# A change to a kernel

A Trainium2 kernel in Tile. Each change is traced through the code before it is run; then its result is given, and at the end why.

## The reference

~~~python
import jax, jax.numpy as jnp
from jax import lax
import numpy as np
D_MODEL = 1024
BATCH = 1
SEQ = 2048
DEPTH = 1
N_MIXERS = 2
MLSTM_HEADS = 4
MLSTM_DK = 128
MLSTM_DV = D_MODEL // MLSTM_HEADS
MLSTM_CHUNK = 128
QK_WIDTH = MLSTM_HEADS * MLSTM_DK
V_WIDTH = MLSTM_HEADS * MLSTM_DV
N_GATE_COLS = 4 * MLSTM_HEADS
MLSTM_IN_WIDTH = 2 * QK_WIDTH + 2 * V_WIDTH + N_GATE_COLS
FORGET_BIAS = 3.0
POOL_WINDOWS = (2, 4, 8, 16)
POOL_GROUPS = len(POOL_WINDOWS)
POOL_GROUP_WIDTH = D_MODEL // POOL_GROUPS
D_FF = 4 * D_MODEL
PLE_DIM = 256
N_MLSTM_LAYERS = (DEPTH + N_MIXERS - 1) // N_MIXERS
N_POOL_LAYERS = DEPTH // N_MIXERS
EPS = 1e-6
kernel_name = 'hybrid_mlstm_pool_encoder'
def rmsnorm(x, gain):
    x32 = x.astype(jnp.float32)
    y = x32 * lax.rsqrt(jnp.mean(jnp.square(x32), axis=-1, keepdims=True) + EPS)
    return (y * gain.astype(jnp.float32)).astype(x.dtype)
def mlstm_scan(q, k, v, i_pre, f_pre):
    B, H, S, DK = q.shape
    DV = v.shape[-1]
    L = MLSTM_CHUNK
    NC = S // L
    def chunks(t):
        return jnp.moveaxis(t.reshape((B, H, NC, L) + t.shape[3:]), 2, 0)
    qc, kc, vc = chunks(q), chunks(k), chunks(v)
    ic = chunks(i_pre)
    bc = jnp.cumsum(chunks(jax.nn.log_sigmoid(f_pre)), axis=-1)
    lower = jnp.tril(jnp.ones((L, L), dtype=bool))
    def step(carry, xs):
        C, n, m = carry
        q_, k_, v_, i_, b_ = xs
        b_last = b_[..., -1]
        log_d = jnp.where(lower, b_[..., :, None] - b_[..., None, :] + i_[..., None, :], -jnp.inf)
        log_inter = b_ + m[..., None]
        m_t = jnp.maximum(log_inter, jnp.max(log_d, axis=-1))
        d = jnp.exp(log_d - m_t[..., None])
        inter = jnp.exp(log_inter - m_t)
        s = jnp.einsum('bhtd,bhsd->bhts', q_, k_) * d
        num = jnp.einsum('bhts,bhsv->bhtv', s, v_) + inter[..., None] * jnp.einsum('bhtd,bhvd->bhtv', q_, C)
        den = jnp.sum(s, axis=-1) + inter * jnp.einsum('bhtd,bhd->bht', q_, n)
        h = num / jnp.maximum(jnp.abs(den), jnp.exp(-m_t))[..., None]
        log_w = b_last[..., None] - b_ + i_
        m_new = jnp.maximum(b_last + m, jnp.max(log_w, axis=-1))
        w = jnp.exp(log_w - m_new[..., None])
        decay = jnp.exp(b_last + m - m_new)
        C = decay[..., None, None] * C + jnp.einsum('bhsv,bhsd->bhvd', w[..., None] * v_, k_)
        n = decay[..., None] * n + jnp.einsum('bhs,bhsd->bhd', w, k_)
        return (C, n, m_new), h
    init = (jnp.zeros((B, H, DV, DK), jnp.float32),
            jnp.zeros((B, H, DK), jnp.float32),
            jnp.zeros((B, H), jnp.float32))
    _, hs = lax.scan(step, init, (qc, kc, vc, ic, bc))
    return jnp.moveaxis(hs, 0, 2).reshape(B, H, S, DV)
def mlstm_mixer(xn, w_in, b_gates, head_norm, w_out):
    B, S, _ = xn.shape
    u = xn @ w_in
    q, k, v, o, g = jnp.split(u, [QK_WIDTH, 2 * QK_WIDTH, 2 * QK_WIDTH + V_WIDTH,
                                  2 * QK_WIDTH + 2 * V_WIDTH], axis=-1)
    q = q.reshape(B, S, MLSTM_HEADS, MLSTM_DK).transpose(0, 2, 1, 3).astype(jnp.float32)
    k = (k.reshape(B, S, MLSTM_HEADS, MLSTM_DK).transpose(0, 2, 1, 3).astype(jnp.float32)
         * (MLSTM_DK ** -0.5))
    v = v.reshape(B, S, MLSTM_HEADS, MLSTM_DV).transpose(0, 2, 1, 3).astype(jnp.float32)
    g = g.reshape(B, S, 4, MLSTM_HEADS).astype(jnp.float32) + b_gates.astype(jnp.float32)
    g = g.transpose(2, 0, 3, 1)
    h_fwd = mlstm_scan(q, k, v, g[0], g[1])
    flip = lambda t: jnp.flip(t, axis=2)
    h_bwd = flip(mlstm_scan(flip(q), flip(k), flip(v), flip(g[2]), flip(g[3])))
    h = (h_fwd + h_bwd).transpose(0, 2, 1, 3)
    h = h * lax.rsqrt(jnp.mean(jnp.square(h), axis=-1, keepdims=True) + EPS)
    h = h * head_norm.astype(jnp.float32).reshape(MLSTM_HEADS, MLSTM_DV)
    h = h.reshape(B, S, V_WIDTH) * jax.nn.sigmoid(o.astype(jnp.float32))
    return h.astype(xn.dtype) @ w_out
def pool_mixer(xn, w_in, w_grp, scale, w_out):
    B, S, D = xn.shape
    u = (xn @ w_in).astype(jnp.float32)
    cs = jnp.concatenate([jnp.zeros((B, 1, D), jnp.float32), jnp.cumsum(u, axis=1)], axis=1)
    t = jnp.arange(S)
    pooled = []
    for gi, win in enumerate(POOL_WINDOWS):
        c0, c1 = gi * POOL_GROUP_WIDTH, (gi + 1) * POOL_GROUP_WIDTH
        lo = jnp.clip(t - win // 2, 0, S)
        hi = jnp.clip(t + win - win // 2, 0, S)
        csg = cs[:, :, c0:c1]
        mean = (csg[:, hi] - csg[:, lo]) / (hi - lo).astype(jnp.float32)[None, :, None]
        pooled.append(mean)
    y = jnp.concatenate(pooled, axis=-1) - u
    y = jnp.einsum('bsgc,gcd->bsgd', y.reshape(B, S, POOL_GROUPS, POOL_GROUP_WIDTH),
                   w_grp.astype(jnp.float32)).reshape(B, S, D)
    y = y * scale.astype(jnp.float32)
    return y.astype(xn.dtype) @ w_out
def sqrelu_mlp(xn, w1, w2):
    return jnp.square(jax.nn.relu(xn @ w1)) @ w2
def setup_inputs(seed: int = 0) -> dict:
    key = jax.random.key(seed)
    ks = jax.random.split(key, 24)
    def nrm(k, shape, fan_in):
        return jax.random.normal(k, shape, jnp.float32) * (fan_in ** -0.5)
    def gain(k, shape):
        return 1.0 + 0.05 * jax.random.normal(k, shape, jnp.float32)
    nA, nB = N_MLSTM_LAYERS, N_POOL_LAYERS
    gate_base = jnp.array([0.0, FORGET_BIAS, 0.0, FORGET_BIAS], jnp.float32)[None, :, None]
    return {
        'x': jax.random.normal(ks[0], (BATCH, SEQ, D_MODEL), jnp.float32),
        'p': jax.random.normal(ks[1], (DEPTH, BATCH, SEQ, PLE_DIM), jnp.float32),
        'norm_mix': gain(ks[2], (DEPTH, D_MODEL)),
        'norm_mlp': gain(ks[3], (DEPTH, D_MODEL)),
        'norm_ple': gain(ks[4], (DEPTH, D_MODEL)),
        'norm_final': gain(ks[5], (D_MODEL,)),
        'mlstm_w_in': nrm(ks[6], (nA, D_MODEL, MLSTM_IN_WIDTH), D_MODEL),
        'mlstm_b_gates': gate_base + 0.1 * jax.random.normal(ks[7], (nA, 4, MLSTM_HEADS), jnp.float32),
        'mlstm_head_norm': gain(ks[8], (nA, V_WIDTH)),
        'mlstm_w_out': nrm(ks[9], (nA, V_WIDTH, D_MODEL), V_WIDTH),
        'pool_w_in': nrm(ks[10], (nB, D_MODEL, D_MODEL), D_MODEL),
        'pool_w_grp': nrm(ks[11], (nB, POOL_GROUPS, POOL_GROUP_WIDTH, POOL_GROUP_WIDTH), POOL_GROUP_WIDTH),
        'pool_scale': gain(ks[12], (nB, D_MODEL)),
        'pool_w_out': nrm(ks[13], (nB, D_MODEL, D_MODEL), D_MODEL),
        'mlp_w1': nrm(ks[14], (DEPTH, D_MODEL, D_FF), D_MODEL),
        'mlp_w2': nrm(ks[15], (DEPTH, D_FF, D_MODEL), D_FF),
        'ple_w': nrm(ks[16], (DEPTH, PLE_DIM, D_MODEL), PLE_DIM),
        'ple_gate_w': nrm(ks[17], (DEPTH, D_MODEL, D_MODEL), D_MODEL),
        'ple_gate_b': 0.02 * jax.random.normal(ks[18], (DEPTH, D_MODEL), jnp.float32),
    }
def reference(x, p, norm_mix, norm_mlp, norm_ple, norm_final,
              mlstm_w_in, mlstm_b_gates, mlstm_head_norm, mlstm_w_out,
              pool_w_in, pool_w_grp, pool_scale, pool_w_out,
              mlp_w1, mlp_w2, ple_w, ple_gate_w, ple_gate_b):
    h = x
    for i in range(DEPTH):
        xn = rmsnorm(h, norm_mix[i])
        j = i // N_MIXERS
        if i % N_MIXERS == 0:
            mix = mlstm_mixer(xn, mlstm_w_in[j], mlstm_b_gates[j], mlstm_head_norm[j], mlstm_w_out[j])
        else:
            mix = pool_mixer(xn, pool_w_in[j], pool_w_grp[j], pool_scale[j], pool_w_out[j])
        h = h + mix
        h = h + sqrelu_mlp(rmsnorm(h, norm_mlp[i]), mlp_w1[i], mlp_w2[i])
        gate = jax.nn.sigmoid((rmsnorm(h, norm_ple[i]) @ ple_gate_w[i] + ple_gate_b[i]).astype(jnp.float32))
        h = h + (gate * (p[i] @ ple_w[i]).astype(jnp.float32)).astype(h.dtype)
    return rmsnorm(h, norm_final)
_drawn_inputs = setup_inputs
def setup_inputs(seed=0):
    import zlib
    import numpy as np
    out = dict(_drawn_inputs(seed))
    spreads = {}
    factors = {'norm_ple': 23.113, 'ple_gate_b': 57.812}
    for name, (base, spread) in spreads.items():
        noise = np.random.default_rng([zlib.crc32(name.encode()), seed]).standard_normal(out[name].shape)
        drawn = base * np.exp(spread * noise) if base else spread * noise
        out[name] = __import__('jax').numpy.asarray(drawn.astype(out[name].dtype))
    for name, factor in factors.items():
        out[name] = (out[name] * factor).astype(out[name].dtype)
    return out
~~~

## The kernel

This version passes the check below. Parts that the changes do not touch are left out, as marked.

~~~python
from contextlib import ExitStack
import concourse.bass as bass
import concourse.tile as tile
from concourse import mybir
from concourse.masks import make_identity
from concourse._compat import with_exitstack
F32 = mybir.dt.float32
F32R = mybir.dt.float32r
AF = mybir.ActivationFunctionType
ALU = mybir.AluOpType
AX = mybir.AxisListType
PSUM = bass.MemoryType.PSUM
DRAM = bass.MemoryType.DRAM
P = 128
S = 2048
D = 1024
KD = D // P
NC = S // P
H = 4
# ... lines 20 to 29 left out
QC, KC, VC, OC, GC = 0, 512, 1024, 2048, 3072
# ... lines 31 to 50 left out
):
# ... lines 52 to 57 left out
    sb = ctx.enter_context(tc.tile_pool(name="sb", bufs=1))
    def ps_mm(name):
        return psm.tile([P, 512], F32, tag="mm", bufs=4, name=name)
    def ps_tr(name):
        return psm.tile([P, 512], F32, tag="tr", bufs=3, name=name)
    def ps_s(name):
        return psm.tile([P, 512], F32, tag="s", bufs=1, name=name)
    def Ht(name, shape, dt=F32):
        return sb.tile(shape, dt, tag="H", bufs=NH, name=name)
    def Ot(name, shape, dt=F32):
        return sb.tile(shape, dt, tag="O", bufs=NO, name=name)
    def St(name, shape, dt=F32):
        return sb.tile(shape, dt, tag="S", bufs=6, name=name)
# ... lines 71 to 111 left out
    kq_d = dram.tile([NC, P, 2, H, P], F32, name="kq_d")
    kt_d = dram.tile([NC * P, 4, P], F32, name="kt_d")
    g_d = dram.tile([NC, 16, P], F32, name="g_d")
    v_d = dram.tile([NC, P, D], F32, name="v_d")
    og_d = dram.tile([NC, P, KD, P], F32, name="og_d")
    cb_d = dram.tile([NC, P, H, DVX], F32, name="cb_d")
    h1_d = dram.tile([NC, P, D], F32, name="h1_d")
    nm_d = dram.tile([NC, 2, H, P], F32, name="nm_d")
    in_d = dram.tile([NC, 2, H, P], F32, name="in_d")
# ... lines 121 to 129 left out
    def split(hi, lo, src, eng=None):
        A.copy(hi, src)
        (eng or V).tensor_tensor(lo, src, hi.bitcast(F32), op=ALU.subtract)
# ... lines 133 to 145 left out
    def mm3(ps, lh, ll, rh, rl, first, last, **kw):
        TE.matmul(ps, lh, rh, start=first, stop=False, **kw)
        TE.matmul(ps, lh, rl, start=False, stop=False, **kw)
        TE.matmul(ps, ll, rh, start=False, stop=last, **kw)
    class Weight:
# ... lines 151 to 153 left out
        def dma(self):
            self.st = Ht("wst", self.shape)
            at = 0
            for src in self.srcs:
                n = src.shape[-1]
                SP.dma_start(self.st[..., at:at + n], src)
                at += n
        def prep(self, eng=None):
            self.hi = Ht("whi", self.shape, F32R)
            self.lo = Ht("wlo", self.shape, F32R)
            split(self.hi, self.lo, self.st, eng)
            self.st = None
    def cols_w(w, c0, n=P):
        return Weight(w[:, c0:c0 + n].rearrange("(k p) n -> p k n", p=P), [P, KD, n])
    def rows_w(w, r0):
        return Weight(w[r0:r0 + P, :], [P, D])
    class Job:
        def __init__(self, groups, weights=(), side=()):
            self.groups, self.weights, self.side = groups, list(weights), list(side)
            self.ready = False
            self.at = [[] for _ in self.groups]
    def run(jobs):
        def dma(i):
            if i < len(jobs):
                for w in jobs[i].weights:
                    w.dma()
        for i, j in enumerate(jobs):
            if i == 0 and j.ready:
                dma(1)
            elif i == 0:
                dma(0)
                for w in j.weights:
                    w.prep()
                dma(1)
            dma(i + 2)
            nxt = [w.prep for w in jobs[i + 1].weights] if i + 1 < len(jobs) else []
            if any(j.at):
                for i, g in enumerate(j.groups):
                    for f in j.at[i] + (nxt if i == 0 else []) + [g]:
                        f()
            else:
                weave(j.groups, nxt + j.side)
    class Prep:
# ... lines 197 to 202 left out
        def dma(self):
            if self.raw is None:
                self.raw = []
                for j in range(4):
                    t = Ot("raw", [P, D])
                    SP.dma_start(t, self.load(j))
                    self.raw.append(t)
        def square(self, j):
            if j == 0:
                self.ss, self.xs = small("ss"), []
            xs = Ht("xs", [P, D])
            A.activation(xs, self.raw[j], AF.Square, scale=1.0 / 32.0, accum_out=self.ss[:, j:j + 1])
            self.xs.append(xs)
# ... lines 216 to 223 left out
        def tr(self, k):
            pt = ps_tr("pt")
# ... lines 226 to 232 left out
        def dma1(self, j):
            self.raw = self.raw or []
            t = Ot("raw", [P, D])
            SP.dma_start(t, self.load(j))
            self.raw.append(t)
        def norm1(self, j):
            ss = small("ss1")
            xs = Ht("xs", [P, D])
# ... lines 241 to 244 left out
        def tr1(self, j):
            pts = []
            if self.hi[0] is None:
                for k in range(0, KD, 2):
                    hl = [Ht("xT", [P, 2, 512], F32R) for _ in range(2)]
                    for i in range(2):
                        self.hi[k + i], self.lo[k + i] = hl[0][:, i], hl[1][:, i]
                    self.pair.append(hl)
            for g4 in range(2):
                pt = ps_tr("pt")
                for i in range(4):
                    k = g4 * 4 + i
                    TE.transpose(pt[:, i * P:(i + 1) * P], self.xs1[:, k * P:(k + 1) * P], ident)
                pts.append(pt)
            sl = slice(j * P, (j + 1) * P)
            for i in range(2):
                for g4 in range(2):
                    hi, lo = self.pair[g4 * 2 + i]
                    A.copy(hi[:, :, sl], pts[g4][:, i * 256:(i + 1) * 256].rearrange("p (k t) -> p k t", t=P))
                for g4 in range(2):
                    hi, lo = self.pair[g4 * 2 + i]
                    V.tensor_tensor(lo[:, :, sl], pts[g4][:, i * 256:(i + 1) * 256].rearrange("p (k t) -> p k t", t=P),
                                    hi[:, :, sl].bitcast(F32), op=ALU.subtract)
        def steps(self):
            return [self.dma, self.norm] + [lambda k=k: self.tr(k) for k in range(KD)]
    def shuffle(dst, m, srcs, tile_=Ht):
        y = tile_("y", [P, 8, 4, 32])
        for j in range(4):
            V.transpose(y[:, :, j, :], srcs[j].rearrange("p (b i) -> p b i", i=32))
        for q in range(4):
            G.dma_start(dst[8 * m:8 * m + 8, :, q].rearrange("b i e -> i b e"),
                        y[32 * q:32 * q + 32].rearrange("i b j t -> i b (j t)"))
    def shuffled(src, m, tile_=Ht):
        z = tile_("z", [P, 2, 512])
        SP.dma_start(z, src[8 * m:8 * m + 8].rearrange("(k b) i q e -> (b i) k (q e)", b=4))
        return z
    def by_tile(z):
        return z.rearrange("p (q j t) -> p j q t", q=4, j=4)
    def by_quad(d, t):
        q = t % 4
        return d[t - q:t - q + 4, 32 * q:32 * q + 32]
    class Early(Prep):
        order = staticmethod(by_tile)
        rows = staticmethod(lambda d, t: by_quad(d, t))
        def __init__(self, load, gain, name):
            super().__init__(load, gain)
            self.d = dram.tile([32, 32, 4, P], F32, name=name)
            self.z = [None] * 4
        def norm(self):
            ss = small("sse4")
            junk = Ht("junk", [P, D])
            for j in range(4):
                A.activation(junk, self.raw[j], AF.Square, scale=1.0 / 32.0, accum_out=ss[:, j:j + 1])
            r = rstd(ss[:, :4], 4)
            for j in range(4):
                V.tensor_scalar_mul(self.raw[j], self.raw[j], r[:, j:j + 1])
        def put(self, m):
            shuffle(self.d, m, [t[:, m * 256:(m + 1) * 256] for t in self.raw])
            if m == 3:
                self.raw = None
        def get(self, m):
            self.z[m] = shuffled(self.d, m)
        def tr(self, k):
            t = Ht("xT", [P, 2, 512], F32R)
            g = self.gain[:, k:k + 1]
            z = self.z[k // 2][:, k % 2]
            A.activation(t[:, 0], z, AF.Copy, scale=g)
            V.scalar_tensor_tensor(t[:, 1], z, g, t[:, 0].bitcast(F32), op0=ALU.mult, op1=ALU.subtract)
            self.hi[k], self.lo[k] = t[:, 0], t[:, 1]
        def early(self):
            return [self.dma, self.norm] + [lambda m=m: self.put(m) for m in range(4)]
        def gets(self):
            return [lambda m=m: self.get(m) for m in range(4)]
        def trs(self):
            return [lambda k=k: self.tr(k) for k in range(KD)]
    gcol = const.tile([P, P], F32, name="gcol")
    wcol = const.tile([P, P], F32, name="wcol")
# ... lines 322 to 330 stand in the diff
        return f
    def as_(like, t):
        return t.rearrange("p c (q t) -> p c q t", q=4) if len(like.shape) == 4 else t
    kty = {}
    def k_shuffle(t, h, c0):
        for m in range(2):
            if h == 0:
                kty[c0, m] = Ht("y", [P, 8, H, 32])
            y = kty[c0, m]
            V.transpose(y[:, :, h, :], t[:, 2 * m:2 * m + 2].rearrange("p c (b i) -> p (c b) i", i=32))
            if h == H - 1:
                for a in range(4):
                    (G if c0 >= 8 else SP).dma_start(kt_d[(c0 + 2 * m) * P:(c0 + 2 * m + 2) * P, a].rearrange("(b i) e -> i b e", i=32),
                                y[32 * a:32 * a + 32].rearrange("i b h j -> i b (h j)"))
                del kty[c0, m]
    def kq_evac(qk, h):
        def f(ps, c0):
            t = St("ev", [P, 4, P])
            tv = as_(ps, t)
            if qk == 0:
                A.activation(tv, ps, AF.Copy, scale=DK ** -0.5)
            else:
                V.tensor_copy(tv, ps)
            SP.dma_start(kq_d[c0:c0 + 4, :, qk, h, :].rearrange("c p t -> p c t"), t)
            if qk == 0:
                k_shuffle(t, h, c0)
        return f
    def o_evac(j):
        def f(ps, c0):
            t = St("ev", [P, 4, P])
            act(as_(ps, t), ps, AF.Sigmoid)
# ... lines 362 to 370 stand in the diff
            def f():
                ps = ps_mm("psv")[:, :n + 16 * gate]
                pr = prs[tt // 4]
                sl = slice((tt % 4) * P, (tt % 4 + 1) * P)
                if blk == 1 and c0 == 0 and tt == 0:
                    for k in range(KD):
                        for xk in (pr.hi, pr.lo):
                            TE.matmul(ps, xk[k][:, sl], ws[k // nk].hi[:, k % nk], start=k == 0 and xk is pr.hi, stop=False)
                    for k in range(KD):
                        TE.matmul(ps, pr.hi[k][:, sl], ws[k // nk].lo[:, k % nk], start=False, stop=k == KD - 1)
                else:
                    for k in range(KD):
                        w = ws[k // nk]
                        mm3(ps, pr.hi[k][:, sl], pr.lo[k][:, sl], w.hi[:, k % nk], w.lo[:, k % nk],
                            k == 0, k == KD - 1)
                t = St("ev", [P, 512])[:, :n]
                (A.copy if tt % 2 else V.tensor_copy)(t, ps[:, :n])
                SP.dma_start(pr.rows(v_d, blk * 8 + tt)[..., c0:c0 + n], t)
                if gate:
                    if tt == 0:
                        gt[blk] = sb.tile([P, 8, 16], F32, tag="gt", name="gt")
                    V.tensor_copy(gt[blk][:, tt], ps[:, n:])
            return f
        return [group(tt) for tt in range(8)]
    def w_rows(k0, k1, c0, n):
        return w_in[k0 * P:k1 * P, c0:c0 + n].rearrange("(k p) n -> p k n", p=P)
    def v_jobs(prs, blk):
        wa = [Weight(w_rows(k, k + 2, VC, 512), [P, 2, 512]) for k in range(0, KD, 2)]
        wb = [Weight(w_rows(k, k + 4, VC + 512, 256), [P, 4, 256]) for k in range(0, KD, 4)]
        wc = [Weight([w_rows(k, min(k + 3, KD), c0, n) for c0, n in ((VC + 768, 256), (GC, 16))],
                     [P, min(3, KD - k), 272]) for k in range(0, KD, 3)]
        b, c = v_groups(prs, blk, 512, 256, wb, 4), v_groups(prs, blk, 768, 256, wc, 3)
        return Job(v_groups(prs, blk, 0, 512, wa, 2), wa), Job(c + b, wc + wb)
    def gate_rows(blk):
        pt = ps_tr("ptg")[:, :P]
        TE.transpose(pt, gt[blk].rearrange("p c g -> p (c g)"), ident)
        t = sb.tile([P, P], F32, tag="gr", name="gr")
        V.tensor_copy(t, pt)
        for c in range(8):
            d = g_d[blk * 8:blk * 8 + 8]
            if blk == 1:
                SP.dma_start(d[c], t[c * 16:c * 16 + 16])
            else:
                q = c % 4
                SP.dma_start(d[c - q:c - q + 4, :, 32 * q:32 * q + 32].rearrange("c g t -> g c t"),
                             t[c * 16:c * 16 + 16].rearrange("g (c t) -> g c t", c=4))
    gate_rc = {}
    def gate_prep():
        ga = Ht("ga", [P, 8, P])
        gb_ = Ht("gb", [P, 8, P])
        z = lambda i: (ga if i < 8 else gb_)[:, i % 8, :]
        sm = sb.tile([P, 16], F32, tag="gsm", name="sm")
        bi, bf = sm[:, 0:1], sm[:, 1:2]
        for d in range(2):
            for gi in range(2):
                SP.dma_start(
                    sm[64 * d:64 * d + 64, gi:gi + 1],
                    b_gates[0, 2 * d + gi].unsqueeze(1).broadcast_to([H, NC]).unsqueeze(2))
                SP.dma_start(z(4 + gi)[64 * d:64 * d + 64, :],
                             g_d[:, (2 * d + gi) * 4:(2 * d + gi) * 4 + 4].rearrange("c h t -> h c t"))
        I, F = z(4), z(5)
        V.tensor_scalar_add(I, I, bi)
        V.tensor_scalar_add(F, F, bf)
        na, e, u, ln, dn, ru = z(0), z(1), z(2), z(3), z(6), z(7)
        V.scalar_tensor_tensor(na, F, -1.0, F, op0=ALU.mult, op1=ALU.min)
        act(e, na, AF.Exp)
        V.tensor_scalar_add(u, e, 1.0)
        act(ln, u, AF.Ln)
        V.scalar_tensor_tensor(dn, u, -1.0, e, op0=ALU.add, op1=ALU.subtract)
        V.reciprocal(ru, u)
        V.tensor_tensor(dn, dn, ru, op=ALU.mult)
# ... lines 442 to 447 left out
        for o_, l_, n_ in zip(dirs(b), dirs(lf), dirs(ones)):
# ... lines 449 to 472 left out
        for (o_, g_, i_) in zip(dirs(M), dirs(g), (m0[0:64], m0[64:128])):
# ... lines 474 to 491 left out
    def gate_cols():
        g, w, em = (gate_rc[nm] for nm in ("g", "w", "em"))
        pt = ps_tr("ptg")
# ... lines 495 to 498 left out
    def cols(t, d, c):
        return t.rearrange("p (d h c) -> p d h c", d=2, h=H)[:, d, :, c]
    def kt_load(c):
        t = St("kt", [P, 4, H, 32])
        SP.dma_start(t, kt_d[c * P:(c + 1) * P].rearrange("p a (h j) -> p a h j", h=H))
        return t
    def wk_of(kt, d, c):
        wk = Ht("wk", [P, 2, H, P], F32R)
        hi, lo = wk[:, 0].rearrange("p h (a j) -> p h a j", a=4), wk[:, 1].rearrange("p h (a j) -> p h a j", a=4)
        w = cols(wcol, d, c)
        for h in range(H):
            A.activation(hi[:, h], kt[:, :, h], AF.Copy, scale=w[:, h:h + 1])
        for h in range(H):
            V.scalar_tensor_tensor(lo[:, h], kt[:, :, h], w[:, h:h + 1], hi[:, h].bitcast(F32), op0=ALU.mult, op1=ALU.subtract)
        return wk
    def v_load(c):
        t = Ht("vst", [P, D])
        SP.dma_start(t, v_d[c])
        return t.rearrange("p (h v) -> p h v", h=H)
    def v_split(t, eng=None):
        r = [Ht("vh", [P, H, DVX], F32R), Ht("vl", [P, H, DVX], F32R)]
# ... lines 520 to 522 left out
        split(r[0][:, :, 0:DV], r[1][:, :, 0:DV], t, eng)
        return r
    def state_update(C, wk, vx, d, c):
        Cn = Ht("Cn", [P, H, DVX])
        for h in range(H):
            pu = (ps_tr if d == 1 and h % 2 else ps_mm)("pu")[:, :DVX]
# ... lines 529 to 535 left out
    def state_split(C, eng=None):
        r = [Ht("Chi", [P, H, DVX], F32R), Ht("Clo", [P, H, DVX], F32R)]
        split(r[0], r[1], C, eng)
# ... lines 539 to 554 left out
    class Chunk:
# ... lines 556 to 558 left out
        def dma(self):
            c = self.c
            self.kq = Ht("kq", [P, 2, H, P])
            SP.dma_start(self.kq, kq_d[c])
            self.mb = Ht("mb", [P, 2, H, P])
            SP.dma_start(self.mb, nm_d[c].partition_broadcast(P))
            self.ib = Ht("ib", [P, 2, H, P])
            SP.dma_start(self.ib, in_d[c].partition_broadcast(P))
        def dma1(self):
# ... lines 568 to 570 left out
            if c < NC - 1:
                self.cs = Ht("cst", [P, H, DVX])
                SP.dma_start(self.cs, cb_d[c])
        def split_v(self):
# ... lines 575 to 577 left out
        def dma2(self):
# ... lines 579 to 581 left out
            self.xt = Ot("xt", [P, D])
            SP.dma_start(self.xt, x[c * P:(c + 1) * P, :])
        def scores(self):
            self.pS = ps_s("pS")
            for h in range(H):
                TE.matmul(self.pS[:, h * P:(h + 1) * P], self.kq[:, 0, h], self.kq[:, 1, h], start=True, stop=True)
        def pre(self):
# ... lines 589 to 591 left out
            for d in range(2):
                for h in range(H):
# ... lines 594 to 598 left out
        def weights(self):
            self.pT = [Ht("pTh", [P, 2, H, P], F32R), Ht("pTl", [P, 2, H, P], F32R)]
            for d in range(2):
                V.tensor_tensor(self.mb[:, d], self.pS.rearrange("p (h t) -> p h t", h=H), self.mb[:, d], op=ALU.mult)
# ... lines 603 to 606 left out
        def q_split(self):
            self.qs = [Ht("qsh", [P, 2, H, P], F32R), Ht("qsl", [P, 2, H, P], F32R)]
            split(self.qs[0], self.qs[1], self.ib, G)
# ... lines 610 to 612 left out
        def nums(self, d):
            C = Chunk.Cs if d == 0 else self.cb
            self.nt[d] = Ht("nt", [P, H, DVE])
            for h in range(H):
                pn = ps_mm("pn")[:, :DVX]
# ... lines 618 to 621 left out
        def state(self):
            if self.c < NC - 1:
                Chunk.Cf = state_update(Chunk.Cf, self.wk, self.vx, 0, self.c)
                Chunk.Cs = [Ht("Chi", [P, H, DVX], F32R), Ht("Clo", [P, H, DVX], F32R)]
# ... lines 626 to 629 left out
        def norm(self):
            c, nt = self.c, self.nt
            rd = small("rd")
            for d in range(2):
                den = nt[d][:, :, DV]
                r = rd[:, d * H:(d + 1) * H]
# ... lines 636 to 639 left out
            jk = Ht("jk", [P, H, DV])
            for h in range(H):
                a, b = nt[0][:, h, 0:DV], nt[1][:, h, 0:DV]
                A.activation(a, a, AF.Copy, scale=rd[:, h:h + 1])
                V.scalar_tensor_tensor(a, b, rd[:, H + h:H + h + 1], a, op0=ALU.mult, op1=ALU.add)
                A.activation(jk[:, h], a, AF.Square, scale=1.0 / 16.0, accum_out=ss[:, h:h + 1])
            self.ss, self.hr = ss, jk
        def norm_end(self):
            rh = rstd(self.ss[:, :H], H)
            jk, nt = self.hr, self.nt
            for h in range(H):
                A.activation(jk[:, h], nt[0][:, h, 0:DV], AF.Copy, scale=rh[:, h:h + 1])
        def transposes(self):
# ... lines 653 to 655 left out
            for g4 in range(2):
                pt = ps_tr("pth")
# ... lines 658 to 662 left out
                split(self.hi[:, ks], self.lo[:, ks], self.og[:, ks], V)
        def out(self, n):
            ps = ps_mm("pso")
            sl = slice(n * 512, (n + 1) * 512)
            for k in range(KD):
                mm3(ps, self.hi[:, k], self.lo[:, k], wo[k].hi[:, sl], wo[k].lo[:, sl], k == 0, k == KD - 1)
            V.tensor_tensor(self.xt[:, sl], ps, self.xt[:, sl], op=ALU.add)
# ... lines 670 to 672 left out
    NQ = S // 256
# ... lines 674 to 679 left out
    def products(A_, B_, n, after):
        ps = [None] * 3
        def product(i, an, bn, bk):
            def f():
                first = ps[bk] is None
                if first:
                    ps[bk] = (ps_mm, ps_mm, ps_tr)[bk]("p" + "abc"[bk])
                for k in range(n):
                    ah, al = A_.get(an, k)
                    bh, bl = B_.get(bn, k)
                    mm3(ps[bk], ah, al, bh, bl, first and k == 0, k == n - 1, skip_group_check=not first)
                after(i, ps[bk])
# ... lines 692 to 701 left out
    class Left:
        def __init__(self, n):
            self.n, self.ops = n, {}
        def preps(self, eng, eng2=None):
# ... lines 706 to 721 left out
            def op(names, src, cut):
                def f():
                    t = src()
                    hl = hi_lo(t.shape)
                    split(hl[0], hl[1], t)
# ... lines 727 to 737 left out
    class Left1(Left):
# ... lines 739 to 741 left out
        def dma(self):
            self.r = []
            for j in range(2):
                t = Ot("wst", [P, 4, 256])
                SP.dma_start(t, w1[j * 512:j * 512 + 512, self.f * 256:self.f * 256 + 256].rearrange("(k p) n -> p k n", p=P))
                self.r.append(t)
    class Left2(Left):
        def __init__(self, q, p0, n):
            super().__init__(n)
            self.q, self.p0 = q, p0
        def dma(self):
            n, p0 = self.n, self.p0
            if n > 2:
                self.r = []
                for c in range(2):
                    t = Ht("hst", [P, n, 256])
                    SP.dma_start(t, hid_d[self.q, :, c, p0:p0 + n])
                    self.r.append(t)
            else:
                t = Ht("hst", [P, 2, n, 256])
                self.r = [t[:, 0], t[:, 1]]
                SP.dma_start(t, hid_d[self.q, :, :, p0:p0 + n])
    class Right2:
        def __init__(self, p):
            self.p, self.ops = p, {}
        def dma(self):
            self.r = []
            for j in range(2):
                t = Ht("wst", [P, 2, 512])
                SP.dma_start(t, w2[(2 * self.p + j) * P:(2 * self.p + j + 1) * P, :].rearrange("p (l n) -> p l n", l=2))
                self.r.append(t)
        def preps(self):
# ... lines 774 to 778 left out
            def t34():
                self.t.append(Ht("ta", [P, 2, 512]))
# ... lines 781 to 783 left out
            def op(names, src):
                def f():
                    t = src()
                    hl = hi_lo(t.shape)
                    split(hl[0], hl[1], t)
# ... lines 789 to 798 left out
    class Right1:
        def __init__(self):
            self.z, self.ops = {}, {}
        def split(self, nm):
            for m in range(2):
                hl = hi_lo([P, 2, 512])
                split(hl[0], hl[1], self.z[nm, m])
                self.ops[nm, m] = hl
# ... lines 807 to 809 left out
    class Tokens0(Right1):
        rows = staticmethod(lambda d, t: d[t])
        def steps(self, t):
            s = {}
            def load():
                s["raw"] = Ot("raw", [P, D])
                SP.dma_start(s["raw"], h1_d[t])
            def norm():
                xs, ss = Ht("xs", [P, D]), small("ss1")
# ... lines 819 to 822 left out
            def tr():
                z = Ot("zt", [P, KD, P])
                for g4 in range(2):
                    pt = ps_tr("pt")
# ... lines 827 to 830 left out
                sl = slice((t % 4) * P, (t % 4 + 1) * P)
                SP.dma_start(x0_d[t // 4, :, :, sl].rearrange("k p t -> p k t"), z)
            return [load, norm, tr]
# ... lines 834 to 852 left out
    class Early_row(Early):
        def norm(self):
            ss = small("sse4")
            junk = Ht("junk", [P, D])
# ... lines 857 to 861 left out
    class Tokens1(Right1):
# ... lines 863 to 866 left out
        def at(self, nm, m, tile_=Ht):
            return shuffled(self.e[int(nm[2]) - 1].d, 2 * (int(nm[1]) - 1) + m, tile_)
        def sums(self, m):
            s = {}
            def load():
                for nm in ("B12", "B22", "B11", "B21"):
                    s[nm] = self.at(nm, m, Ot)
# ... lines 874 to 889 left out
    class Job7:
        def __init__(self, left, B_, n, after, prep=None):
            self.left, self.groups = left, products(left, B_, n, after)
            self.prep = left.preps(V) if prep is None else prep
            self.side, self.post = [], [[] for _ in self.groups]
    def run7(jobs):
        def dma(i):
            if i < len(jobs):
                jobs[i].left.dma()
        for i, j in enumerate(jobs):
            if i == 0:
                dma(1)
            dma(i + 2)
            nxt = jobs[i + 1].prep if i + 1 < len(jobs) else []
# ... lines 904 to 909 left out
            weave([both(g, p_) for g, p_ in zip(j.groups, j.post)], nxt + j.side)
    def up_job(blk, B_, f):
        e = {}
        def put(t, i, l):
            q = blk * 4 + l * 2
# ... lines 915 to 917 left out
        def after(i, ps):
            if i in (0, 2, 3):
                e[i] = St("e", [P, 512])
                A.copy(e[i], ps)
            elif i == 6:
                t = St("e", [P, 512])
                A.activation(t, ps, AF.Relu)
                A.activation(t, t, AF.Square)
                put(t, 1, 0)
            else:
                t = e.pop({1: 0, 4: 3, 5: 2}[i])
                V.tensor_tensor(t, ps, t, op=add_)
# ... lines 930 to 933 left out
    def down_job(q, pairs, rows):
# ... lines 935 to 937 left out
        def after(i, ps):
            if i == 0:
                o.extend(Ot("o", [P, 2, 512]) for _ in range(2))
            if i in (0, 2, 3):
                e[i] = St("e", [P, 512])
                A.copy(e[i], ps)
            elif i == 6:
                A.copy(o[1][:, 0], ps)
                add_to(1)
            else:
                r, c_ = {1: (0, 0), 4: (1, 1), 5: (0, 1)}[i]
                V.tensor_tensor(o[r][:, c_], ps, e.pop({1: 0, 4: 3, 5: 2}[i]), op=add_)
# ... lines 950 to 955 left out
    out_t = out.rearrange("(c t) n -> c t n", t=P)
    def ple_rows(d, t):
        return d[t] if t < NC // 2 else by_quad(d, t)
    class Early_p:
        def __init__(self, t0):
            self.t0 = t0
            self.d = dram.tile([8, 32, 4, P], F32, name=f"p{t0}_d")
        def dma(self):
            self.raw = Ht("praw", [P, 4, PLE])
            if self.t0 >= NC // 2:
                SP.dma_start(self.raw, p[self.t0 * P:(self.t0 + 4) * P, :].rearrange("(j t) n -> t j n", t=P))
            else:
                for j in range(4):
                    SP.dma_start(self.raw[:, j], by_quad(p.rearrange("(c t) n -> c t n", t=P), self.t0 + j))
        def put(self):
            shuffle(self.d, 0, [self.raw[:, j] for j in range(4)], Ot)
            self.raw = None
        def get(self):
            self.z = shuffled(self.d, 0)
        def split(self):
            self.hi, self.lo = Ht("pTh", [P, 2, 512], F32R), Ht("pTl", [P, 2, 512], F32R)
            split(self.hi, self.lo, self.z)
    class Tok:
        def __init__(self, t, pt):
            self.t, self.pt = t, pt
        def load(self):
            self.h2 = Ot("h2", [P, D])
            SP.dma_start(self.h2, ple_rows(h1_d, self.t))
        def norm(self):
            xs, ss = Ht("xs", [P, D]), small("ss1")
            A.activation(xs, self.h2, AF.Square, scale=1.0 / 32.0, accum_out=ss[:, 0:1])
            r = rstd(ss[:, :1], 1)
            V.scalar_tensor_tensor(xs, self.h2, r[:, 0:1], rowc["ple"], op0=ALU.mult, op1=ALU.mult)
            self.xs = xs
        def tr(self, i):
            if i == 0:
                self.hi, self.lo = Ht("xTh", [P, KD, P], F32R), Ht("xTl", [P, KD, P], F32R)
            pt, ks = ps_s("pt"), slice(4 * i, 4 * i + 4)
            for k in range(4):
                TE.transpose(pt[:, k * P:(k + 1) * P], self.xs[:, (4 * i + k) * P:(4 * i + k + 1) * P], ident)
            split(self.hi[:, ks], self.lo[:, ks], pt.rearrange("p (k t) -> p k t", t=P))
        tr0, tr1 = (lambda self: self.tr(0)), (lambda self: self.tr(1))
        def half(self, n):
            if n == 0:
                self.ss = small("ssf")
            sl = slice(n * 512, (n + 1) * 512)
            pg = ps_mm("pg")
            tk = slice((self.t % 4) * P, (self.t % 4 + 1) * P)
            for k in range(KD):
                mm3(pg, self.hi[:, k], self.lo[:, k], wgt[k].hi[:, sl], wgt[k].lo[:, sl], k == 0, k == KD - 1)
            pl = ps_tr("pl")
            for k in range(2):
                mm3(pl, self.pt.hi[:, k, tk], self.pt.lo[:, k, tk], wpl[k].hi[:, sl], wpl[k].lo[:, sl], k == 0, k == 1)
            g, h = St("g", [P, 512]), self.h2[:, sl]
            V.tensor_tensor(g, pg, rowc["gb"][:, sl], op=ALU.add)
            act(g, g, AF.Sigmoid)
            V.tensor_tensor(g, pl, g, op=ALU.mult)
            V.tensor_tensor(h, g, h, op=ALU.add)
            A.activation(g, h, AF.Square, scale=1.0 / 32.0, accum_out=self.ss[:, n:n + 1])
        def fin(self, parts=1):
            V.tensor_tensor(self.ss[:, 2:3], self.ss[:, 0:1], self.ss[:, 1:2], op=ALU.add)
            r = rstd(self.ss[:, 2:3], 1)
            for n in range(parts):
                sl = slice(n * D // parts, (n + 1) * D // parts)
                V.scalar_tensor_tensor(self.h2[:, sl], self.h2[:, sl], r[:, 0:1], rowc["nf"][:, sl], op0=ALU.mult, op1=ALU.mult)
                (G if self.t < NC - 3 else SP).dma_start(ple_rows(out_t, self.t)[..., sl], self.h2[:, sl])
    def x_tile(t):
        return x[t * P:(t + 1) * P, :]
    pa = {1: [Prep(lambda j, s=s: x_tile(8 + s * 4 + j), gains["mix"]) for s in range(2)],
          0: [Early(lambda j, s=s: x_tile(s * 4 + j), gains["mix"], f"mix{s}_d") for s in range(2)]}
    jobs = {}
    seq = []
# ... lines 1028 to 1041 stand in the diff
    p0 = pa[1][0]
    p0.dma1(0)
    rowc["mix"] = Ht("row_mix", [P, D])
    SP.dma_start(rowc["mix"], norm_mix[0].partition_broadcast(P))
    v0.weights[0].dma()
    p0.dma1(1)
    for w in v0.weights[1:]:
        w.dma()
    p0.dma1(2)
    p0.dma1(3)
    p0.norm1(0)
    v0.weights[0].prep()
    p0.tr1(0)
    v0.weights[1].prep(G)
    v0.weights[2].prep()
    v0.weights[3].prep(G)
    p0.norm1(1)
    v0g = list(v0.groups)
    v0g[0]()
    p0.tr1(1)
    pa[1][1].dma()
    p0.norm1(2)
    p1 = pa[1][1]
    p1.square(0)
    p1.square(1)
    v0g[1]()
    gain_load("mix", norm_mix[0])
    gain_load("hn", head_norm[0])
    p0.tr1(2)
    p0.norm1(3)
    p1.square(2)
    p1.square(3)
    p1.scale()
    v0g[2]()
    p0.tr1(3)
    strict()
    v0.groups = [lambda: weave(v0g[3:4], pa[1][1].steps()[2:])] + v0g[4:]
    jobs[1, "k"][0].side.append(lambda: gate_rows(1))
    for nm, pr in (("k", pa[0][0]), ("q", pa[0][1])):
        e = pr.early()
        for j, f in zip(jobs[1, nm], (e[0:1], e[1:2], e[2:4], e[4:6])):
            j.side += f
    o = jobs[1, "o"]
    o[5].side += pa[0][0].gets()
    o[6].groups, o[7].groups = [o[6].groups[0], o[7].groups[0]], [o[6].groups[1], o[7].groups[1]]
    o[6].weights, o[7].weights = o[6].weights + o[7].weights, []
    o[7].side += pa[0][0].trs() + pa[0][1].gets()
    u1, u0 = jobs[0, "v"]
    u0.groups = [lambda: weave(u0g[:4], pa[0][1].trs())] + (u0g := list(u0.groups))[4:9] + [
        lambda: gate_rows(0)] + u0g[9:10] + [gate_prep] + u0g[10:]
    bw = []
    for c in range(NC - 1, 0, -1):
        bw.append(bwd_steps(c))
    steps = [bw[0][0]]
    for i, s in enumerate(bw):
        nl = bw[i + 1][0] if i + 1 < len(bw) else (lambda: None)
        steps += [lambda s=s, nl=nl: (nl(), s[1]()), s[2]]
# ... lines 1099 to 1105 stand in the diff
    assert at == len(steps)
    def mk_masks():
        for d in range(2):
            m = const.tile([P, P], F32, name=f"mask{d}")
            G.memset(m, 0.0)
            sgn = 1 if d == 0 else -1
            G.affine_select(out=m, in_=m, pattern=[[sgn, P]], compare_op=ALU.is_ge,
                            fill=NEG, base=0, channel_multiplier=-sgn)
            masks.append(m)
    mk_masks()
    ch = [Chunk(c) for c in range(NC)]
    ORDER = "n0 d1 s e T S n1 d2 k w x q sl m v d o0 o1 me p".split()
    def step(c, nm):
        nx = ch[c + 1] if c + 1 < NC else None
        n2 = ch[c + 2] if c + 2 < NC else None
        f = {"d2": ch[c].dma2, "n0": lambda: ch[c].nums(0), "n1": lambda: ch[c].nums(1), "s": ch[c].state,
             "sl": ch[c].state_lo, "m": ch[c].norm, "me": ch[c].norm_end}
        if c > 0:
            f |= {"o0": lambda: ch[c - 1].out(0), "o1": lambda: ch[c - 1].out(1), "T": ch[c - 1].transposes}
        if nx:
            f |= {"d1": nx.dma1, "S": nx.scores, "k": nx.wk_split, "e": nx.exps, "w": nx.weights,
                  "q": nx.q_split, "v": nx.split_v, "x": nx.split_c}
        if n2:
# ... lines 1129 to 1138 stand in the diff
    tr |= {f"a{i}": w.dma for i, w in enumerate(wo)} | {f"c{i}": w.prep for i, w in enumerate(wo)}
    fin.groups = [tr[nm] if nm in tr else step(0, nm) for nm in TR]
    run(seq)
    x0, x1 = Tokens0(), Tokens1()
    up = [[up_job(b, (x0, x1)[b], f) for f in range(NF // 2)] for b in range(2)]
    def row_load(nm, src):
        rowc[nm] = Ht(f"row_{nm}", [P, D])
        SP.dma_start(rowc[nm], src.partition_broadcast(P))
    XC = 7
    tp = {c: x0.steps(c - XC) for c in range(XC, XC + 8)}
    tp[XC][0] = lambda f=tp[XC][0]: (row_load("mlp", norm_mlp[0]), f())
    ORDER_X = "n0 d1 s e T S n1 d2 k w xl x q sl m v d xn o0 o1 xt me p".split()
    for c in range(1, NC - 1):
        for nm in ORDER_X if c in tp else ORDER:
            if nm in ("xl", "xn", "xt"):
                tp[c][("xl", "xn", "xt").index(nm)]()
            else:
                step(c, nm)()
    TAIL = "d2 W n1 Z1 Z3 T n0 Z2 Z4 o0 m me P1 X1 T15 P2 o1 U3 U1 y0 X2 U2 X3 y1".split()
    l = ch[NC - 1]
    u0 = up[0][0]
    extra = {"T15": l.transposes, "y0": lambda: l.out(0), "y1": lambda: l.out(1), "W": u0.left.dma,
             "P1": lambda: [f() for f in u0.prep[:3]], "P2": lambda: [f() for f in u0.prep[3:]],
             "X1": lambda: x0.split("B11"), "X2": lambda: x0.split("B21"), "X3": lambda: x0.split("T2")}
    extra |= {f"Z{i}": lambda nm=nm: x0.zload(nm) for i, nm in ((1, "B11"), (2, "B21"), (3, "B12"), (4, "B22"))}
    extra |= {f"U{i}": lambda i=i: x0.sums(f"T{i}") for i in (1, 2, 3)}
    for nm in TAIL:
        extra[nm]() if nm in extra else step(NC - 1, nm)()
    order = [bn for _, bn, _ in SEVEN]
    for i, nm in enumerate(order[3:]):
        u0.post[i].append(lambda nm=nm: x0.split(nm))
    u0.post[1].insert(0, lambda: x0.sums("T4"))
    side = [lambda: row_load("mlp", norm_mlp[0])] + [f for e in x1.e for f in e.early()]
    side += [f for m in range(2) for f in x1.sums(m)]
    for i, f in enumerate(side):
        up[0][1 + i * 12 // len(side)].side.append(f)
    lastu = up[0][-1]
    up[0][-2].side += [lambda: x1.zload(order[0]), lambda: x1.zload(order[1])]
    for i, nm in enumerate(order):
        lastu.post[i].append(lambda nm=nm: x1.split(nm))
        if i + 2 < 7:
            lastu.post[i].insert(0, lambda nm=order[i + 2]: x1.zload(nm))
    ENTER = [0, 0, 4, 8, 10, 13, 16, 19, 21, 24, 27, 29, 32, 35, 37, 40]
    pairs = [Right2(i) for i in range(NF // 2)]
    n = ENTER[-1] + NQ
    down = [down_job(s % NQ, [pr for pr, e in zip(pairs, ENTER) if e <= s < e + NQ], (x0 if s % NQ < 4 else x1).rows)
            for s in range(n)]
    for i in range(2, NF // 2):
        e0, e1 = ENTER[i - 1], ENTER[i]
        down[max(e0 - 1, 0)].side.append(pairs[i].dma)
        steps = pairs[i].preps()
        for j, f in enumerate(steps):
            down[e0 + j * (e1 - e0) // len(steps)].side.append(f)
    for pr in pairs[:2]:
        up[1][-2].side.append(pr.dma)
        up[1][-1].side += pr.preps()
    pp = [Early_p(t) for t in (0, 4, 8, 12)]
    toks = [Tok(t, pp[t // 4]) for t in range(NC)]
    for g in range(4):
        down[16 + 4 * g].side.append(pp[g].dma)
        down[18 + 4 * g].side.append(pp[g].put)
    late = {41: [lambda: row_load("ple", norm_ple[0]), toks[0].load, toks[1].load, wgt[0].dma, wgt[1].dma],
            42: [wgt[0].prep, wgt[1].prep, wgt[2].dma, toks[2].load, toks[0].norm],
            43: [wgt[2].prep, wgt[3].dma, wgt[4].dma, lambda: row_load("gb", gate_b[0])],
            44: [wgt[3].prep, wgt[4].prep, wgt[5].dma, wgt[6].dma, toks[0].tr0, pp[0].get, toks[3].load],
            45: [wgt[5].prep, wgt[6].prep, wgt[7].dma, toks[0].tr1, toks[1].norm],
            46: [wgt[7].prep, wpl[0].dma, wpl[1].dma, pp[0].split],
            47: [wpl[0].prep, wpl[1].prep, lambda: row_load("nf", norm_final)]}
    for s, fs in late.items():
        down[s].side += fs
    run7(up[0] + up[1] + down)
    for t in range(NC):
# ... lines 1211 to 1218 left out
        if t % 4 == 2 and t + 2 < NC:
            pp[t // 4 + 1].split()
# ... lines 1221 to 1223 left out
        if t > 0:
            toks[t - 1].fin()
        if t + 2 < NC:
            toks[t + 2].norm()
    toks[NC - 1].fin(2)
_INS = ["x", "p", "norm_mix", "norm_mlp", "norm_ple", "norm_final", "mlstm_w_in", "mlstm_b_gates",
        "mlstm_head_norm", "mlstm_w_out", "mlp_w1", "mlp_w2", "ple_w", "ple_gate_w", "ple_gate_b"]
def kernel(**inputs):
# ... lines 1232 to 1236 left out
    for name in _INS:
        a = _np.ascontiguousarray(inputs[name])
        arrays[f"in_{name}"] = a
        args.append(nc.dram_tensor(f"in_{name}", a.shape, mybir.dt.from_np(a.dtype), kind="ExternalInput").ap())
    o = nc.dram_tensor("out_0", (1, S, D), F32, kind="ExternalOutput").ap()
# ... lines 1242 to 1245 left out
~~~

## The check

Each version is built for the chip and then run in the instruction-level simulator with its race detector on. The run must end, and the outputs must be finite and agree with the reference within bounds. A version can fail by a data race, a semaphore race, a deadlock, NaN or inf, wrong values, a read of memory that it has not written, or a refusal by the build. The simulator fills memory that was never written with NaN and refuses most reads of bytes that still belong to an earlier tile. Tile gives a tile its slot at its first write; tiles of one tag take their slots in the order in which the code first writes them, while other ready work may be reordered; a deadlock over slots is found when the kernel is built.

## Change 1, to the kernel above

~~~diff
--- before.py
+++ after.py
@@ -322,9 +322,9 @@
     ecol = const.tile([P, P], F32, name="ecol")
     dcb = const.tile([P, P], F32, name="dcb")
     gt = {}
-    def feat_group(w, pr, evac, c0):
+    def feat_group(w, pr, evac, c0, bank=ps_mm):
         def f():
-            ps = ps_mm("psf")
+            ps = bank("psf")
             for k in range(KD):
                 mm3(ps, w.hi[:, k], w.lo[:, k], pr.hi[k], pr.lo[k], k == 0, k == KD - 1)
             evac(pr.order(ps), c0)
@@ -362,9 +362,9 @@
             V.tensor_scalar_mul(t, t, gains["hn"][:, j:j + 1])
             SP.dma_start(og_d[c0:c0 + 4, :, j, :].rearrange("c p t -> p c t"), t)
         return f
-    def slab_job(prs, blk, col, evac):
+    def slab_job(prs, blk, col, evac, banks=(ps_mm, ps_mm)):
         w = cols_w(w_in, col)
-        return Job([feat_group(w, prs[s], evac, blk * 8 + s * 4) for s in range(2)], [w])
+        return Job([feat_group(w, prs[s], evac, blk * 8 + s * 4, banks[s]) for s in range(2)], [w])
     def v_groups(prs, blk, c0, n, ws, nk):
         gate = c0 + n == D
         def group(tt):
@@ -1028,14 +1028,14 @@
     for b in (1, 0):
         jobs[b, "v"] = v_jobs(pa[b], b)
         jobs[b, "k"] = [slab_job(pa[b], b, KC + h * P, kq_evac(0, h)) for h in range(H)]
-        jobs[b, "q"] = [slab_job(pa[b], b, QC + h * P, kq_evac(1, h)) for h in range(H)]
+        jobs[b, "q"] = [slab_job(pa[b], b, QC + h * P, kq_evac(1, h), (ps_mm, (ps_tr, ps_mm)[b])) for h in range(H)]
         jobs[b, "o"] = [slab_job(pa[b], b, OC + j * P, o_evac(j)) for j in range(KD)]
     o, q = jobs[0, "o"], jobs[0, "q"]
     qa = Job([j.groups[0] for j in q], [w for j in q for w in j.weights])
     qb = Job([j.groups[1] for j in q])
-    fin = Job([], o[7].weights)
+    fin = Job([], o[6].weights + o[7].weights)
     seq = [j for nm in "vkqo" for j in jobs[1, nm]]
-    seq += [jobs[0, "v"][1], jobs[0, "v"][0]] + jobs[0, "k"] + o[:7] + [qa, fin]
+    seq += [jobs[0, "v"][1], jobs[0, "v"][0]] + jobs[0, "k"] + o[:6] + [qa, fin]
     strict(V, A, TE)
     v0 = jobs[1, "v"][0]
     v0.ready = True
@@ -1099,7 +1099,7 @@
     o = jobs[0, "o"]
     u1.groups = [(u1g := list(u1.groups))[0], steps[0], u1g[1], gate_cols, steps[1], u1g[2], lambda: weave(u1g[3:], steps[2:9])]
     at = 9
-    for j in jobs[0, "k"][:3] + o[:7] + [qa]:
+    for j in jobs[0, "k"] + o[:6] + [qa]:
         j.at[0].append(steps[at])
         j.at[1].append(steps[at + 1])
         at += 2
@@ -1129,10 +1129,10 @@
             f |= {"d": n2.dma, "p": n2.pre}
         return f.get(nm, lambda: None)
     TR = (
-        "D1 a0 D c0 a1 o7a v0 p0 S0 a2 o7b b0 c1 x0 e0 d_ S k0 w0 a3 q0 b1 c2 p_ a4 n0 c3 e s d1 d2 sl k w a5 "
-        "n1 x b2 q d c4 a6 b3 c5 v m c6 p a7 me c7").split()
+        "D1 a0 D c0 o6a a1 o6b o7a v0 p0 S0 a2 o7b b0 c1 x0 e0 d_ S k0 w0 a3 q0 b1 c2 p_ a4 n0 c3 e s d1 d2 sl k w a5 "
+        "n1 v x b2 q m d c4 a6 me b3 c5 p c6 a7 c7").split()
     z = ch[0]
-    tr = {"o7a": o[7].groups[0], "o7b": o[7].groups[1], "D": z.dma, "D1": z.dma1, "p0": z.pre, "v0": z.split_v,
+    tr = {"o6a": o[6].groups[0], "o6b": o[6].groups[1], "o7a": o[7].groups[0], "o7b": o[7].groups[1], "D": z.dma, "D1": z.dma1, "p0": z.pre, "v0": z.split_v,
           "x0": z.split_c, "e0": z.exps, "S0": z.scores, "k0": z.wk_split, "w0": z.weights, "q0": z.q_split,
           "d_": ch[1].dma, "p_": ch[1].pre}
     tr |= {f"b{i}": g for i, g in enumerate(qb.groups)}
~~~

### Trace

1. Hunks in order.
 - `feat_group` gains `bank=ps_mm`; the psf tile may now use tag "tr" (3 banks) instead of "mm" (4 banks).
 - `slab_job` gains `banks`, indexed by `s`.
 - Q slabs pass `(ps_mm, (ps_tr, ps_mm)[b])`. `fin` now owns the weights of `o[6]` and `o[7]`, and `seq` keeps `o[:6]`.
 - Backward-scan steps are attached to `jobs[0,"k"] + o[:6] + [qa]`, formerly `k[:3] + o[:7] + [qa]`. This moves accesses to `kt_d`, `v_d`, `cb_d` and to tags "H" and "S".
 - `TR` gains `o6a`, `o6b`; `v`, `m`, `c6` and a few others move.
 - `tr` maps `o6a`, `o6b` to `o[6].groups`.

2. Banks. For b=1 the tuple is `(ps_mm, ps_mm)`, unchanged. For b=0 the second Q group, c0=4, takes a "tr" tile. `ps_tr` returns [P, 512] F32, 2048 bytes, one bank, the same shape as `ps_mm`. `mm3` starts with `start=True` at k=0 and stops at k=7, so its group is closed in its own bank, and `pr.order(ps)` (`by_tile`) accepts the same shape. VectorE reads the bank in `V.tensor_copy(tv, ps)`, which is a legal PSUM source, and two live tiles have separate slots. The bank change holds.

3. Is every block-0 O group still emitted once? `seq` emits o[0]..o[5]. `o[6]` and `o[7]` each have two groups, and all four names occur once in `TR`. The regrouping `o[6].groups, o[7].groups = ...` acts on `o = jobs[1, "o"]`, so the block-0 jobs are intact. `o = jobs[0, "o"]` is rebound before the scan loop and before `tr`.

4. Who prepares the weights of o6 and o7? `fin` has index i+1 during `qa`. `dma(i + 2)` in job o[5] loads both into `wst`, and `nxt` in `qa` is emitted at group 0. Both `whi`/`wlo` pairs are therefore written before `o6a` reads them. The peak of tag "H" depends on `NH`, whose line is left out, so no slot total can be formed.

5. Does `TR` read anything too early? `m` needs both numerators; `n0` and `n1` stand ahead of it. `v` and `x` need `d1`, which precedes them. `o6a` and `o7a` write `og_d[0:4]` before `d2`. Each `c{i}` follows `a{i}`: a6 ... c6, a7 ... c7. Neither o-part nor weight order breaks here.

6. Scan-step count. There are 15 chunks in `bw` (15 down to 1), so `len(steps)` = 1 + 30 = 31. The jobs number 4 + 6 + 1 = 11, two steps each, from 9: 9 + 22 = 31. `assert at == len(steps)` holds. The old list also had 11 jobs, but it skipped `k[3]`.

7. Which chunk does each step touch? `steps[0]` is `bw[0][0]`. For i ≥ 0, `steps[1+2i]` runs `nl()`, which is `bw[i+1][0]` for chunk 14-i, then `s[1]` of chunk 15-i; `steps[2+2i]` runs `s[2]`.
 - k[0]: steps 9, 10 (i=4). The first part of chunk 10, then the remainder of chunk 11.
 - k[1]: steps 11, 12 (i=5). First part of chunk 9.
 - k[2]: steps 13, 14 (i=6). First part of chunk 8.
 - k[3]: steps 15, 16 (i=7). First part of chunk 7.
 - o[0]: steps 17, 18 (i=8). First part of chunk 6.
 - qa: steps 29, 30 (i=14), the end of the scan.
 Chunks 8 to 15 are block 1, complete long before. Chunk 7 is the first of block 0.

8. When is `kt_d` of chunk 7 written? `k_shuffle` transposes each head into `kty[c0, m]` and stores only under `if h == H - 1`, in the job of head 3, `jobs[0,"k"][3]`. Chunk 7 lies in c0=4, m=1, rows `(4+2)*P : (4+4)*P` = 768:1024, stored by that job's second group. No earlier job writes these rows; heads 0 to 2 only fill SBUF.

9. In `run`, a job with `at` emits `j.at[i] + (nxt if i == 0 else []) + [g]`. For k[3] this gives steps[15], the weight preparations, group 0 (chunks 0-3), steps[16], group 1 (chunks 4-7). So `bw[8][0]` for chunk 7 is emitted before both groups, and before the only write of `kt_d[896:1024]`.

10. Does `bw[8][0]` read `kt_d`? The body of `bwd_steps` is left out. The printed parts point one way: the variable is `nl`, called one chunk ahead; `kt_load` and `v_load` are separate DMA helpers, with `wk_of(kt, d, c)` taking an already loaded `kt`. `steps[0]` also stands before `gate_cols`, which fills `wcol`, so part 0 fits a pure load. A `kt_load` in `s[1]` would run at step 17, in o[0], and be safe. The old list left `k[3]` without steps, which put step 15 in o[0], just after the store.

11. Would anything order the load behind the store if it is in part 0? Tile derives dependencies from traced access order. With the read first, it is not a read-after-write but a write-after-read: the store in group 1 waits for the load. Both are issued on SP, but the dependency alone settles it. The load gets [P, 4, H, 32] of DRAM bytes never written, NaN-filled. No race is involved, because the order is fixed the wrong way round.

12. Is `v_d` of chunk 7 ready? Both block-0 V jobs precede `k` in `seq`, so that half of the load is sound. At step 17 chunk 6 is loaded after k[3], also sound. Only chunk 7 is exposed.

13. Weighing. Bank choice, counts, weights and `TR` order close. The scan step moved into k[3] prefetches chunk 7 ahead of the head-3 store of its keys. If part 0 of `bwd_steps` contains `kt_load`, as its use suggests, the failure is certain on every schedule: a read of never-written `kt_d` bytes, with NaN following from it. The first event is the unwritten read. The remaining doubt is the hidden body of `bwd_steps`, and to a lesser degree the unseen `NH`.

Verdict before the run: it reads memory that it has not written, or goes out of bounds (chance of passing: 14 in 100).

### Result

The version produced NaN or inf.

~~~text
NonfiniteError: kt_d_77 has 65536 nan elements, 100%
~~~

## Trying a fix

Steps 8 to 11 found this fault. `kt_d_77` likely names the `kt_d` tensor, and 65536 = 128 * 4 * 128 is one whole chunk; 100% NaN fits chunk 7 in full. The repair must issue `steps[15]` after the last group of `jobs[0, "k"][3]`, with scan order kept.

~~~diff
--- before.py
+++ after.py
@@ -1100,7 +1100,7 @@
     u1.groups = [(u1g := list(u1.groups))[0], steps[0], u1g[1], gate_cols, steps[1], u1g[2], lambda: weave(u1g[3:], steps[2:9])]
     at = 9
-    for j in jobs[0, "k"] + o[:6] + [qa]:
+    for j in jobs[0, "k"][:3] + o[:1] + o[:6] + [qa]:
         j.at[0].append(steps[at])
-        j.at[1].append(steps[at + 1])
+        j.at[0 if at == 15 else 1].append(steps[at + 1])
         at += 2
     assert at == len(steps)
~~~

The list still holds 11 entries, so the count ends at 31. `o[0]` now issues steps 15, 16 and 17 before its weight preparation and group 0, then step 18 before group 1; both groups of `k[3]` have stored by then. Three scan steps in a row stand where fewer prepared weights are live, so a slot deadlock is unlikely. The remaining doubt is a second fault in the reordered `TR`, hidden by the first. Chance of passing: 88 in 100.

The patched version passed the check.

The run confirms that `steps[15]`, once issued behind both groups of `k[3]`, reads written keys; the patched version was not run on a chip. The patch cures the fault by tracing the store before the load, so that the load waits for the store, as it did before the change. It gives up the scan steps in `k[3]` and bunches three ahead of group 0 in `o[0]`. The try rests on the left-out body of `bwd_steps`. No run tested the `TR` hunk alone.

## Why change 1 failed

The deciding rule is that of traced order, since Tile derives dependencies from the order in which accesses are traced: a DRAM read traced before its only write gets the old bytes. Before the change, `k[:3] + o[:7] + [qa]` left `k[3]` without scan steps and so held `steps[15]` back to `o[0]`. A chip would be harmed too, because chunk 7's keys would be whatever HBM held.

The trace in hindsight. The cause was right, and step 13's "The first event is the unwritten read" fits a message that finds the NaN fill in the `kt_d` data itself. The class in the verdict was off: the check reported this read as NaN or inf, not as a read of unwritten memory. Steps 7 to 9 decided it.

Step 10 rested on the left-out body of `bwd_steps`. The results support its guess that part 0 loads `kt_d`: a load in `s[1]` would have come after the store, and moving `steps[15]` behind the store was enough to pass. Step 4's open doubt about `NH` is settled: a deadlock over slots is found when the kernel is built, and the failing version was built and reached the simulator. The patched version has the same `fin` weights and `TR`, and it passed.

To carry over. When scan steps are redistributed over producer jobs, find for each prefetching step which chunk it loads. Then check that every store of the bytes it reads, here the group that stores that chunk's last head, has been emitted before it, because an equal step count proves nothing about this.
